# A change to a kernel

A Trainium2 kernel in Tile for eight cores. Each change is traced through the code before it is run; then its result is given, and at the end why.

## The inputs

From the reference program:

~~~python
D_MODEL = 1024
BATCH = 1
SEQ = 512
DEPTH = 2
CTX_LEN = 256
GRID_W = 64
HEAD_DIM = 64
D_MIX = D_MODEL
NA_HEADS = D_MIX // (4 * HEAD_DIM)
NA_WIDTH = NA_HEADS * HEAD_DIM
CONV_CH = D_MIX // 4
WA_HEADS = D_MIX // (2 * HEAD_DIM)
WA_KV_HEADS = WA_HEADS // 4
WA_QW = WA_HEADS * HEAD_DIM
WA_KVW = WA_KV_HEADS * HEAD_DIM
NA_WIN_ROWS = 8
NA_WIN_COLS = 16
CONV_WIDTH = 3
WA_WINDOW = 128
WA_BLOCK = 128
FFN_DIM = 4 * D_MODEL
ROPE_BASE = 10000.0
EPS = 1e-6
NEG_INF = -1e30
IN_SPLITS = (NA_WIDTH, NA_WIDTH, NA_WIDTH, CONV_CH, CONV_CH, CONV_CH, WA_QW, WA_KVW, WA_KVW)
IN_OFF = tuple(int(v) for v in np.cumsum((0,) + IN_SPLITS))
IN_WIDTH = IN_OFF[-1]
kernel_name = "hymba_natten_shortconv_swa_prefix_dit"
_drawn_inputs = setup_float32
def setup_float32(seed: int = 0) -> dict:
    key = jax.random.key(0)
    ks = jax.random.split(key, 21)
    f32 = jnp.float32
    def nrm(k, shape, s):
        return jax.random.normal(k, shape, f32) * s
    return {
        "x": nrm(ks[0], (BATCH, SEQ, D_MODEL), 1.0),
        "c": nrm(ks[1], (BATCH, D_MODEL), 1.0),
        "ctx": nrm(ks[2], (BATCH, CTX_LEN, D_MODEL), 1.0),
        "c_ctx": nrm(ks[3], (D_MODEL,), 1.0),
        "w_mod": nrm(ks[4], (DEPTH, D_MODEL, 6 * D_MODEL), 0.5 * D_MODEL ** -0.5),
        "b_mod": nrm(ks[5], (DEPTH, 6 * D_MODEL), 0.02),
        "g_norm1": 1.0 + nrm(ks[6], (DEPTH, D_MODEL), 0.02),
        "g_norm2": 1.0 + nrm(ks[7], (DEPTH, D_MODEL), 0.02),
        "w_in": nrm(ks[8], (DEPTH, D_MODEL, IN_WIDTH), D_MODEL ** -0.5),
        "na_q_gain": 1.0 + nrm(ks[9], (DEPTH, HEAD_DIM), 0.02),
        "na_k_gain": 1.0 + nrm(ks[10], (DEPTH, HEAD_DIM), 0.02),
        "na_rpb": nrm(ks[11], (DEPTH, NA_HEADS, 2 * NA_WIN_ROWS - 1, 2 * NA_WIN_COLS - 1), 0.1),
        "conv_w": nrm(ks[12], (DEPTH, CONV_WIDTH, CONV_CH), CONV_WIDTH ** -0.5),
        "conv_bias": nrm(ks[13], (DEPTH, CONV_CH), 0.02),
        "wa_q_gain": 1.0 + nrm(ks[14], (DEPTH, HEAD_DIM), 0.02),
        "wa_k_gain": 1.0 + nrm(ks[15], (DEPTH, HEAD_DIM), 0.02),
        "wa_sink": nrm(ks[16], (DEPTH, WA_HEADS), 0.5),
        "g_out": 1.0 + nrm(ks[17], (DEPTH, D_MIX), 0.02),
        "w_o": nrm(ks[18], (DEPTH, D_MIX, D_MODEL), D_MIX ** -0.5),
        "w_fc1": nrm(ks[19], (DEPTH, D_MODEL, FFN_DIM), D_MODEL ** -0.5),
        "w_fc2": nrm(ks[20], (DEPTH, FFN_DIM, D_MODEL), FFN_DIM ** -0.5),
    }
def setup_float32(seed=0):
    import zlib
    import numpy as np
    out = dict(_drawn_inputs(seed))
    spreads = {}
    factors = {'g_norm1': 6.416,
     'g_norm2': 4.627,
     'na_q_gain': 8.0,
     'na_k_gain': 8.0,
     'na_rpb': 8.0,
     'conv_bias': 64.0,
     'wa_q_gain': 8.0,
     'wa_k_gain': 8.0,
     'wa_sink': 8.0,
     'g_out': 6.621}
    for name, (base, spread) in spreads.items():
        noise = np.random.default_rng([zlib.crc32(name.encode()), seed]).standard_normal(out[name].shape)
        drawn = base * np.exp(spread * noise) if base else spread * noise
        out[name] = __import__('jax').numpy.asarray(drawn.astype(out[name].dtype))
    for name, factor in factors.items():
        out[name] = (out[name] * factor).astype(out[name].dtype)
    return out
def setup_inputs():
    return {k: jnp.asarray(v).astype(jnp.bfloat16) for k, v in setup_float32(0).items()}
~~~

## The kernel

This version passes the check below. Parts that the changes do not touch are left out, as marked.

~~~python
import numpy as np
import ml_dtypes
import concourse.bass as bass
from concourse import mybir
A = mybir.AluOpType
AF = mybir.ActivationFunctionType
# ... lines 7 to 12 stand in the diff
EPS = 1e-6
NEG = -1e30
T0 = 32
def input_shard_spec():
    return {
        "x": (None, None, ALL),
        "ctx": (None, None, ALL),
        "g_norm1": (None, ALL),
        "g_norm2": (None, ALL),
        "na_rpb": (None, J4, None, None),
        "conv_w": (None, None, J4),
        "conv_bias": (None, J4),
        "wa_sink": (None, J4),
        "w_o": (None, None, ALL),
# ... lines 27 to 29 left out
def _tables():
    d = np.arange(64)
    inv = 10000.0 ** (-(np.arange(16) / 16.0))
# ... lines 33 to 58 left out
    cs = np.clip(c - 8, 0, 48)
    ok = (c[None] >= cs[:, None]) & (c[None] < cs[:, None] + 16)
    nm = np.where(ok, 0.0, NEG).astype(np.float32)
    nm = np.concatenate([nm, nm])
    eh = np.zeros((31, 128), np.float32)
    eh[np.arange(31), 78 - np.arange(31)] = 1.0
    sel = np.zeros((2, 24, 2, 128), np.float32)
    for p in range(2):
        for r in range(p, 8, 2):
            sel[p, 3 * r, 0, :] = 1.0 / 512
            sel[p, 3 * r + 1, 1, 64:] = 1.0 / 256
            sel[p, 3 * r + 2, 1, :64] = 1.0 / 256
    ind = np.zeros((128, 2, 3), np.float32)
    ind[:, 0, 0] = 1.0
    ind[64:, 1, 1] = 1.0
    ind[:64, 1, 2] = 1.0
    return rope, sq, wm, nm, eh, sel, ind
def kernel(tc, ins, outs):
    nc = tc.nc
    out = outs[0]
# ... lines 79 to 91 stand in the diff
    j_s, p_s, g_s = pid_s // 2, pid_s % 2, pid_s // 4
    p_t = nc.tensor.snap(pid_t % 2)
    t128 = nc.tensor.snap(p_t * 128)
    t256 = nc.tensor.snap(p_t * 256)
    from contextlib import ExitStack
    with ExitStack() as es:
        W = es.enter_context(tc.sbuf_pool(name="weights", bufs=1))
        C = es.enter_context(tc.sbuf_pool(name="consts", bufs=1))
        K = es.enter_context(tc.sbuf_pool(name="keep", bufs=1))
        T = es.enter_context(tc.sbuf_pool(name="tmp", bufs=2))
        PS = es.enter_context(tc.psum_pool(name="ps", bufs=1))
        def b1(name="b1"):
            return PS.tile([128, 512], F32, name=name, tag="b1", bufs=4)
        def b2(name="b2"):
# ... lines 106 to 122 stand in the diff
        load_mod(0, 1)
        load_mod(0, 0)
        adma(out=v1[16:28], in_=ins["b_mod"].rearrange("l (m c) -> (l m) c", m=6)[:, bass.ds(pid_a * 128, 128)])
        adma(out=v1[28:30], in_=ins["g_norm1"][:, :])
        adma(out=v1[30:32], in_=ins["g_norm2"][:, :])
        win = [W.tile([128, 8, 10, 64], BF, name=f"win{l}") for l in range(2)]
        wo = [W.tile([128, 4, 2, 128], BF, name=f"wo{l}") for l in range(2)]
        w1 = [W.tile([128, 8, 512], BF, name=f"w1{l}") for l in range(2)]
        w2 = [W.tile([128, 4, 1024], BF, name=f"w2{l}") for l in range(2)]
        def load_win(l):
            src = ins["w_in"][l].rearrange("(k p) c -> p k c", p=128)
            for b in (1, 2, 0, 3, 4, 5):
                dma(out=win[l][:, :, (7, 1, 2, 9, 6, 8)[b]], in_=src[:, :, bass.ds(j_s * 64 + 256 * b, 64)])
                if b == 1:
                    dma(out=win[l][:, :, 0], in_=src[:, :, bass.ds(g_s * 64 + 2048, 64)])
                if b == 2:
                    dma(out=win[l][:, :, 3], in_=src[:, :, bass.ds(g_s * 64 + 2176, 64)])
                    dma(out=win[l][:, :, 4:6].rearrange("p k a c -> p k (a c)"), in_=src[:, :, bass.ds(j_s * 128 + 1536, 128)])
        def load_wo(l):
            s = ins["w_o"][l]
            dma(out=wo[l][:, :, 0], in_=s[512:1024].rearrange("(j p) c -> p j c", p=128))
            dma(out=wo[l][64:128, :, 1], in_=s[0:256].rearrange("(j p) c -> p j c", p=64))
            dma(out=wo[l][0:64, :, 1], in_=s[256:512].rearrange("(j p) c -> p j c", p=64))
        def load_ffn(l):
# ... lines 147 to 184 stand in the diff
            load_mod(1, m)
# ... lines 186 to 201 stand in the diff
        nc.vector.memset(zmask[:], 0.0)
        xT = [K.tile([128, 256], F32, name=f"xT{c}") for c in range(3)]
        for c in range(3):
            pt = PS.tile([128, 512], F32, name="b1", tag="b1", bufs=4)
            ptb = pt[:].bitcast(BF)
# ... lines 207 to 242 stand in the diff
        nc.tensor.transpose(pvb[:, 0:32], v1[:], identb[0:32, 0:32])
        vT1 = C.tile([128, 32], F32, name="vT1")
        nc.vector.tensor_copy(vT1[:], pvb[:, 0:32])
        cm = C.tile([128, 16], F32, name="cm")
        nc.vector.tensor_scalar(cm[:], vT1[:, 0:16], -80.0, None, A.max)
        nc.scalar.activation(cm[:], cm[:], AF.Exp, scale=-1.0)
        nc.vector.tensor_scalar(cm[:], cm[:], 1.0, None, A.add)
        nc.vector.reciprocal(cm[:], cm[:])
        silu = C.tile([128, 8, 2], HF, name="silu")
        nc.vector.tensor_tensor(silu[:].rearrange("p k c -> p c k"), cm[:].rearrange("p (c k) -> p c k", c=2),
                                vT1[:, 0:16].rearrange("p (c k) -> p c k", c=2), A.mult)
        mod = [C.tile([128, 6, 2], F32, name=f"mod{l}") for l in range(2)]
        amp = [C.tile([128, 2, 2], F32, name=f"amp{l}") for l in range(2)]
        def modulate(l, ms_):
            ps = b1()
            for m in ms_:
                for k in range(8):
                    nc.tensor.matmul(ps[:, 2 * m:2 * m + 2], lhsT=wmod[l][:, k, m], rhs=silu[:, k], start=(k == 0), stop=(k == 7))
            lo, hi = min(ms_), max(ms_) + 1
            nc.vector.tensor_tensor(mod[l][:, lo:hi], ps[:, 2 * lo:2 * hi].rearrange("p (m c) -> p m c", c=2),
                                    vT1[:, 16 + 6 * l + lo:16 + 6 * l + hi].unsqueeze(2).to_broadcast([128, hi - lo, 2]), A.add)
            for n in range(2):
                if 3 * n + 1 in ms_:
# ... lines 266 to 279 stand in the diff
        for l in range(1):
            nc.gpsimd.memset(hc[l][:, :, T0 - 1:T0], 0.0)
            nc.gpsimd.memset(hc[l][:, :, T0 + 256:T0 + 257], 0.0)
# ... lines 283 to 294 stand in the diff
        vT2 = C.tile([128, 18], F32, name="vT2")
# ... lines 296 to 327 stand in the diff
        vx = [K.tile([128, 4, 128], HF, name=f"vx{l}") for l in range(2)]
        def blk(l, k, t):
            return win[l][:, k, 2 * t:2 * t + 2].rearrange("p a c -> p (a c)")
        def proj(l, t, rhs_of, n):
            ps = b1()
            for k in range(8):
                nc.tensor.matmul(ps[:, 0:n], lhsT=blk(l, k, t), rhs=rhs_of(k), start=(k == 0), stop=(k == 7))
            return ps
        def head_norm(ps, n, p0=0):
            rows = slice(p0, 128)
            sq = T.tile([128, 256], BF, name="sqh")
            nc.scalar.activation(sq[rows, 0:n], ps[rows, 0:n], AF.Square)
            pm = b1()
            nc.tensor.matmul(pm[rows, 0:n], lhsT=hmean[rows, p0:128], rhs=sq[rows, 0:n], start=True, stop=True)
            r = T.tile([128, 256], F32, name="rs_h")
            nc.scalar.activation(r[rows, 0:n], pm[rows, 0:n], AF.Ln, bias=eps_t[rows])
            nc.scalar.activation(r[rows, 0:n], r[rows, 0:n], AF.Exp, scale=-0.5)
            return r
        def scaled(dst, ps, gain, r, n, p0=0):
            nc.vector.scalar_tensor_tensor(dst, ps[p0:128, 0:n], gain, r[p0:128, 0:n], A.mult, A.mult)
        def rope(ps, r, gain, tab, dsts):
            qn = T.tile([128, 256], HF, name="qn")
# ... lines 350 to 358 left out
        def kv(l, c):
            h, base = (hc[l], T0) if c == 0 else (hx[l], T0 + 256 * (c - 1))
            ps = proj(l, 0, lambda k: h[:, k, base:base + 256], 256)
            r = head_norm(ps, 256)
            gain = vT2[:, 6 + l:7 + l]
            if c == 0:
                scaled(kTc[l][:], ps, gain, r, 256)
            else:
                rope(ps, r, gain, rk[:, :, 256 * (c - 1):256 * c], [(kTx[l][:, 256 * (c - 1):256 * c], 0, 128)])
            pv_ = b1()
            for t in range(2):
                for k in range(8):
                    nc.tensor.matmul(pv_[:, 128 * t:128 * t + 128], lhsT=h[:, k, base + 128 * t:base + 128 * t + 128], rhs=blk(l, k, 1), start=(k == 0), stop=(k == 7))
            dst = vc[l][:, 0:2] if c == 0 else vx[l][:, 2 * (c - 1):2 * c]
            nc.scalar.copy(dst, pv_[:, 0:256].rearrange("p (t c) -> p t c", t=2))
        def qconv(l, is_x):
            if is_x:
                n, h, off = 256, hx[l], t256
            else:
                n, h, off = 128, hc[l], t128
            qw = T.tile([64, 2, 256], HF, name="qw")
            ps = proj(l, 2, lambda k: h[:, k, bass.ds(off + T0, n)], n)
            r = head_norm(ps, n)
            gain = vT2[:, 4 + l:5 + l]
            if is_x:
                rope(ps, r, gain, rq, [(qw[:, 0, :], 0, 64), (qw[:, 1, :], 64, 64)])
            else:
                for hh in range(2):
                    s = slice(64 * hh, 64 * hh + 64)
# ... lines 388 to 394 stand in the diff
            hi = slice(0, 64)
            nc.scalar.copy(cx[hi, 0:n + 2], ps5[64:128, 0:n + 2])
            u = T.tile([128, 258], F32, name="cu", bufs=1)
            nc.vector.tensor_tensor(u[hi, 0:n + 2], ps5[hi, 0:n + 2], cx[hi, 0:n + 2], A.mult)
            y = T.tile([128, 256], F32, name="cy", bufs=1)
            cw = lambda t: vT2[hi, 10 + 3 * l + t:11 + 3 * l + t]
            nc.vector.tensor_scalar(y[hi, 0:n], u[hi, 0:n], cw(0), vT2[hi, 16 + l:17 + l], A.mult, A.add)
            for t in (1, 2):
                nc.vector.scalar_tensor_tensor(y[hi, 0:n], u[hi, t:t + n], cw(t), y[hi, 0:n], A.mult, A.add)
# ... lines 404 to 409 stand in the diff
            nc.vector.tensor_tensor_reduce(out=ms[:, 0:nk], in0=S[:, 0:nk], in1=mask, scale=1.0,
                                           scalar=sink_ap if sink_ap is not None else -3.0e38, op0=A.add, op1=A.max, accum_out=m[:])
            n = nk
            if sink_ap is not None:
                nc.vector.tensor_copy(ms[:, nk:nk + 1], sink_ap)
                n = nk + 1
            nm_ = T.tile([128, 1], F32, name="negm", bufs=4)
            nc.vector.tensor_scalar(nm_[:], m[:], -1.0, None, A.mult)
            P = T.tile([128, 776], HF, name="P", tag="P", bufs=2)
            s = T.tile([128, 1], F32, name="ssum", bufs=4)
            nc.scalar.activation(P[:, 0:n], ms[:, 0:n], AF.Exp, bias=nm_[:], accum_out=s[:])
            rc = T.tile([128, 1], F32, name="rcp", bufs=4)
            nc.vector.reciprocal(rc[:], s[:])
            nc.vector.tensor_scalar(P[:, 0:nk], P[:, 0:nk], rc[:], None, A.mult)
            pt = b1("pt")
            ptb = pt[:].bitcast(HF)
            for kt in range(nk // 128):
                nc.tensor.transpose(ptb[:, 128 * kt:128 * kt + 128], P[:, 128 * kt:128 * kt + 128], ident)
            return ptb[:, 0:nk].rearrange("p (k q) -> p k q", q=128)
        def attention(l, is_x, qw, qn, o2):
            ni = 2 if is_x else 1
            nq = 128 * ni
            kW = 5 if is_x else 2
            kN = 6 if is_x else 2
            ptw = T.tile([128, 5, 2, 256], HF, name="ptw", bufs=1)
            ptn = T.tile([128, 6, 256], HF, name="ptn", bufs=1)
            wr, nr = slice(0, 64), slice(64, 128)
            for i in range(ni):
                S = b2()
                lq = qn[nr, 128 * i:128 * i + 128]
                nc.tensor.matmul(S[:, 0:256], lhsT=lq, rhs=kTc[l][nr, :], start=True, stop=True)
                if is_x:
                    nc.tensor.matmul(S[:, 256:512], lhsT=lq, rhs=kTx[l][nr, 0:256], start=True, stop=True)
                    nc.tensor.matmul(S[:, 512:768], lhsT=lq, rhs=kTx[l][nr, 256:512], start=True, stop=True)
                pt = softmax_block(S, 128 * kN, nbias[:, l, i, 0:128 * kN], None, "n")
                nc.vector.tensor_copy(ptn[:, 0:kN, 128 * i:128 * i + 128], pt)
            for h in range(2):
                for i in range(ni):
                    S = b2()
                    lq = qw[:, h, 128 * i:128 * i + 128]
                    nc.tensor.matmul(S[:, 0:256], lhsT=lq, rhs=kTc[l][wr, :], start=True, stop=True)
                    if is_x:
                        nc.tensor.matmul(S[:, 256:512], lhsT=lq, rhs=kTx[l][wr, bass.ds(t128, 256)], start=True, stop=True)
                        nc.tensor.matmul(S[:, 512:640], lhsT=lq, rhs=kTx[l][wr, bass.ds(t128 + 256, 128)], start=True, stop=True)
                    pt = softmax_block(S, 128 * kW, wm[:, i, 0:128 * kW], sink[:, 2 * l + h:2 * l + h + 1], "w")
                    nc.scalar.copy(ptw[:, 0:kW, h, 128 * i:128 * i + 128], pt)
            po = b1("po")
            for kt in range(kN):
                lv = vc[l][:, kt, 0:64] if kt < 2 else vx[l][:, kt - 2, 0:64]
                nc.tensor.matmul(po[64:128, 0:nq], lhsT=lv, rhs=ptn[:, kt, 0:nq], start=(kt == 0), stop=(kt == kN - 1))
            nc.vector.tensor_copy(o2[64:128, 0:nq], po[64:128, 0:nq])
            pw = b1("pw")
            pwv = pw[0:64, 0:2 * nq].rearrange("p (h q) -> p h q", h=2)
            for kt in range(kW):
                if kt < 2:
                    lv = vc[l][:, kt, 64:128]
                else:
                    lv = vx[l][:, bass.ds(p_t + (kt - 2), 1), 64:128].rearrange("p o c -> p (o c)")
                nc.tensor.matmul(pwv, lhsT=lv, rhs=ptw[:, kt, :, 0:nq], start=(kt == 0), stop=(kt == kW - 1))
            o1 = T.tile([128, 256], F32, name="o1")
# ... lines 470 to 476 stand in the diff
            sq = T.tile([128, 2, 256], BF, name="sqo", bufs=1)
            nc.scalar.activation(sq[:, 0, 0:n], o1[:, 0:n], AF.Square)
            nc.scalar.activation(sq[:, 1, 0:n], o2[:, 0:n], AF.Square)
# ... lines 480 to 489 stand in the diff
                nc.tensor.matmul(pm[:, t * n:t * n + n], lhsT=sel[:, t], rhs=sg[:], start=True, stop=True)
            r = T.tile([128, 512], F32, name="rs_o", bufs=1)
            nc.scalar.activation(r[:, 0:2 * n], pm[:, 0:2 * n], AF.Ln, bias=eps_t[:])
            nc.scalar.activation(r[:, 0:2 * n], r[:, 0:2 * n], AF.Exp, scale=-0.5)
            op = T.tile([128, 512], HF, name="op", bufs=1)
            nc.vector.scalar_tensor_tensor(op[:, 0:n], o1[:, 0:n], vT2[:, l:l + 1], r[:, 0:n], A.mult, A.mult)
            nc.vector.scalar_tensor_tensor(op[:, n:2 * n], o2[:, 0:n], vT2[:, 2 + l:3 + l], r[:, n:2 * n], A.mult, A.mult)
            dst = ox[l] if is_x else oc
            gather(dst[:], op[:, 0:2 * n], "R p f -> S p R f")
        def w_o(l, c):
            ps = b1()
            if c == 0:
                for hf in range(2):
                    for j in range(4):
                        for t in range(2):
                            nc.tensor.matmul(ps[:, 128 * hf:128 * hf + 128], lhsT=wo[l][:, j, t], rhs=oc[:, 2 * j + hf, 128 * t:128 * t + 128],
                                             start=(j == 0 and t == 0), stop=(j == 3 and t == 1))
            else:
                for j in range(4):
                    for t in range(2):
                        nc.tensor.matmul(ps[:, 0:256], lhsT=wo[l][:, j, t], rhs=ox[l][:, 2 * j + c - 1, 256 * t:256 * t + 256],
# ... lines 511 to 534 stand in the diff
                for m in range(4):
                    for k in range(4):
                        nc.tensor.matmul(ps[:, 256 * m:256 * m + 256], lhsT=w2[l][:, k, 512 * hf + 128 * m:512 * hf + 128 * m + 128], rhs=hm[:, k], start=(k == 0), stop=(k == 3))
                    if m % 2 == 1:
                        d = y[:, 4 * hf + m - 1:4 * hf + m + 1].rearrange("p a b -> p (a b)")
                        s_ = ps[:, 256 * (m - 1):256 * (m + 1)]
                        if m == 1:
# ... lines 542 to 591 stand in the diff
            ffn_out(1, c)
            xb = T.tile([128, 256], BF, name="xb")
            nc.vector.tensor_copy(xb[:], xT[c][:])
            pt = b1("pt")
            ptb = pt[:].bitcast(BF)
            for t in range(2):
                nc.tensor.transpose(ptb[:, 128 * t:128 * t + 128], xb[:, 128 * t:128 * t + 128], identb)
            xt = T.tile([128, 2, 128], BF, name="xt")
            nc.vector.tensor_copy(xt[:].rearrange("p t c -> p (t c)"), ptb[:, 0:256])
            fin = K.tile([128, 2, 8, 128], BF, name="fin", tag="ya", bufs=2)
            gather(fin[:], xt[:], "R p t c -> S p t R c")
            dma(out=out[0, 256 * (c - 1):256 * c].rearrange("(t p) c -> p t c", p=128), in_=fin[:].rearrange("p t r c -> p t (r c)"))
~~~

## The check

Each version is built for the chip and then run in the instruction-level simulator with its race detector on. The run must end, and the outputs must be finite and agree with the reference within bounds. A version can fail by a data race, a semaphore race, a deadlock, NaN or inf, wrong values, a read of memory that it has not written, or a refusal by the build. The simulator fills memory that was never written with NaN and refuses most reads of bytes that still belong to an earlier tile. Tile gives a tile its slot at its first write; tiles of one tag take their slots in the order in which the code first writes them, while other ready work may be reordered; a deadlock over slots is found when the kernel is built. The race detector takes semaphore waits and drains, with what follows from them, as order. Queue order serves between TensorE's matmuls and transposes, except in the row-tile case below; on another engine it does not order a compute instruction's write after an earlier compute instruction's read, whatever the distance. It also counts as data races, when nothing orders them, two engines on one PSUM bank and 32-partition quadrant, reads included; two matmuls from different row tiles of one tiling mode into one bank and quadrant; and two Pool instructions in which different Q7 cores both read or both write the same 16 partitions, the cores being counted from each operand's start partition. A wait on an engine's compute instruction covers its earlier compute instructions. Most reads of SBUF or PSUM bytes last written under another tensor's name are refused, padding included.

## Change 1, to the kernel above

~~~diff
--- before.py
+++ after.py
@@ -7,6 +7,7 @@
 BF = mybir.dt.bfloat16
 F32 = mybir.dt.float32
 HF = mybir.dt.float16
+FR = mybir.dt.float32r
 ALL = ("core_a", "core_b", "hbm")
 J4 = ("core_a", "core_b")
 GROUPS = [list(range(8))]
@@ -79,13 +80,18 @@
     rope_np, sq_np, wm_np, nm_np, eh_np, sel_np, ind_np = _tables()
     bf = lambda a: np.ascontiguousarray(a).astype(ml_dtypes.bfloat16)
     hf = lambda a: np.ascontiguousarray(a).astype(np.float16)
-    sq_d = nc.inline_tensor(hf(sq_np), "c_sq")
+    cn = np.zeros((128, 584), np.uint16)
+    cn[:, 0:384] = hf(sq_np.reshape(128, 384)).view(np.uint16)
+    cn[:, 384:390] = bf(ind_np.reshape(128, 6)).view(np.uint16)
+    cn[:, 390:454] = bf(nm_np).view(np.uint16)
+    cn[0:31, 454:582] = bf(eh_np).view(np.uint16)
+    off = np.zeros((128, 2), np.float32)
+    off[0, 1] = off[1, 0] = -30000.0
+    cn[:, 582:584] = bf(off).view(np.uint16)
+    cn_d = nc.inline_tensor(cn.view(ml_dtypes.bfloat16), "c_small")
     rope_d = nc.inline_tensor(hf(rope_np), "c_rope")
     wm_d = nc.inline_tensor(bf(wm_np), "c_wm")
-    nm_d = nc.inline_tensor(bf(nm_np), "c_nm")
-    eh_d = nc.inline_tensor(bf(eh_np), "c_eh")
     sel_d = nc.inline_tensor(np.ascontiguousarray(sel_np), "c_sel")
-    ind_d = nc.inline_tensor(bf(ind_np), "c_ind")
     pid_s = nc.sync.partition_id()
     pid_a = nc.scalar.partition_id()
     pid_t = nc.tensor.partition_id()
@@ -106,17 +112,21 @@
             return PS.tile([128, 1024], F32, name=name, tag="b2", bufs=2)
         dma = nc.sync.dma_start
         nc.scalar.preload_act_table_set("natural_log_exp_and_others")
-        sqc = C.tile([128, 3, 128], HF, name="sqc")
+        cs = C.tile([128, 584], BF, name="cs")
         xin = T.tile([128, 6, 128], BF, name="xin", tag="P", bufs=2)
         v1 = C.tile([32, 128], BF, name="v1")
         v2 = C.tile([18, 128], BF, name="v2")
         nc.gpsimd.memset(v2[:], 0.0)
+        adma = nc.scalar.dma_start
         dma(out=xin[:, 2:6], in_=ins["x"][0].rearrange("(t p) c -> p t c", p=128))
         dma(out=xin[:, 0:2], in_=ins["ctx"][0].rearrange("(t p) c -> p t c", p=128))
-        adma = nc.scalar.dma_start
+        adma(out=cs[:], in_=cn_d[:, :])
         adma(out=v1[0:8], in_=ins["c"].rearrange("o (k p) -> (o k) p", p=128))
         adma(out=v1[8:16], in_=ins["c_ctx"].rearrange("(k p) -> k p", p=128))
-        adma(out=sqc[:], in_=sq_d[:, :, :])
+        sqc = cs[:, 0:384].bitcast(HF).rearrange("p (a c) -> p a c", a=3)
+        ind = cs[:, 384:390].rearrange("p (a c) -> p a c", a=2)
+        nm = cs[:, 390:454]
+        eh = cs[0:31, 454:582]
         wmod = [W.tile([128, 8, 6, 128], BF, name="wmod", tag="wmod") for l in range(2)]
         def load_mod(l, m):
             dma(out=wmod[l][:, :, m], in_=ins["w_mod"][l].rearrange("(k p) c -> p k c", p=128)[:, :, bass.ds(pid_s * 128 + m * 1024, 128)])
@@ -147,38 +157,31 @@
             dma(out=w1[l][:], in_=ins["w_fc1"][l].rearrange("(k p) c -> p k c", p=128))
             dma(out=w2[l][:], in_=ins["w_fc2"][l].rearrange("(k p) c -> p k c", p=128))
         load_win(0)
-        j_a, p_a = pid_a // 2, pid_a % 2
-        adma(out=v2[0:2], in_=ins["g_out"][:, bass.ds(j_a * 128 + 512, 128)])
-        adma(out=v2[2:4, 64:128], in_=ins["g_out"][:, bass.ds(j_a * 64, 64)])
-        adma(out=v2[2:4, 0:64], in_=ins["g_out"][:, bass.ds(j_a * 64 + 256, 64)])
-        adma(out=v2[4:6, 0:64], in_=ins["wa_q_gain"][:, :])
-        adma(out=v2[4:6, 64:128], in_=ins["wa_q_gain"][:, :])
-        adma(out=v2[6:8, 64:128], in_=ins["na_k_gain"][:, :])
-        adma(out=v2[6:8, 0:64], in_=ins["wa_k_gain"][:, :])
-        adma(out=v2[8:10, 64:128], in_=ins["na_q_gain"][:, :])
-        adma(out=v2[10:16, 0:64], in_=ins["conv_w"].rearrange("l t c -> (l t) c"))
-        adma(out=v2[16:18, 0:64], in_=ins["conv_bias"][:, :])
-        sink_b = C.tile([128, 4], BF, name="sink_b")
-        adma(out=sink_b[:], in_=ins["wa_sink"].rearrange("l h -> (l h)").partition_broadcast(128))
-        ind = C.tile([128, 2, 3], BF, name="ind")
-        adma(out=ind[:], in_=ind_d[:, :, :])
-        sel = C.tile([24, 2, 128], F32, name="sel")
-        adma(out=sel[:], in_=sel_d[bass.ds(p_a, 1)].rearrange("o r t c -> (o r) t c"))
-        rpb_in = C.tile([22, 31], BF, name="rpb_in")
-        for l in range(2):
-            adma(out=rpb_in[11 * l:11 * l + 11], in_=ins["na_rpb"][l, 0][bass.ds(4 - p_a * 4, 11), :])
-        eh = C.tile([31, 128], BF, name="eh")
-        adma(out=eh[:], in_=eh_d[:, :])
-        nm = C.tile([128, 64], BF, name="nm")
-        adma(out=nm[:], in_=nm_d[:, :])
-        for m in range(2, 6):
-            load_mod(0, m)
+        dma(out=v2[0:2], in_=ins["g_out"][:, bass.ds(j_s * 128 + 512, 128)])
+        dma(out=v2[2:4, 64:128], in_=ins["g_out"][:, bass.ds(j_s * 64, 64)])
+        dma(out=v2[2:4, 0:64], in_=ins["g_out"][:, bass.ds(j_s * 64 + 256, 64)])
+        dma(out=v2[4:6, 0:64], in_=ins["wa_q_gain"][:, :])
+        dma(out=v2[4:6, 64:128], in_=ins["wa_q_gain"][:, :])
+        dma(out=v2[6:8, 64:128], in_=ins["na_k_gain"][:, :])
+        dma(out=v2[6:8, 0:64], in_=ins["wa_k_gain"][:, :])
+        dma(out=v2[8:10, 64:128], in_=ins["na_q_gain"][:, :])
+        dma(out=v2[10:16, 0:64], in_=ins["conv_w"].rearrange("l t c -> (l t) c"))
+        dma(out=v2[16:18, 0:64], in_=ins["conv_bias"][:, :])
         rk = C.tile([128, 2, 512], HF, name="rk")
         dma(out=rk[:], in_=rope_d[0].rearrange("a p t -> p a t"))
         rq = C.tile([128, 2, 256], HF, name="rq")
         dma(out=rq[:], in_=rope_d[1].rearrange("a p t -> p a t")[:, :, bass.ds(p_s * 256, 256)])
         wm = C.tile([128, 2, 640], BF, name="wm")
         dma(out=wm[:], in_=wm_d[bass.ds(p_s, 1)].rearrange("o q i k -> (o q) i k"))
+        rpb_in = C.tile([22, 31], BF, name="rpb_in")
+        for l in range(2):
+            dma(out=rpb_in[11 * l:11 * l + 11], in_=ins["na_rpb"][l, 0][bass.ds(4 - p_s * 4, 11), :])
+        sink_b = C.tile([128, 4], BF, name="sink_b")
+        dma(out=sink_b[:], in_=ins["wa_sink"].rearrange("l h -> (l h)").partition_broadcast(128))
+        sel_f = T.tile([24, 2, 128], F32, name="sel_f", tag="sto", bufs=1)
+        dma(out=sel_f[:], in_=sel_d[bass.ds(p_s, 1)].rearrange("o r t c -> (o r) t c"))
+        for m in range(2, 6):
+            load_mod(0, m)
         load_wo(0)
         load_ffn(0)
         for m in range(6):
@@ -186,16 +189,18 @@
         load_win(1)
         load_wo(1)
         load_ffn(1)
-        ident, rot, hmean = sqc[:, 0], sqc[:, 1], sqc[:, 2]
+        ident, rot, hmean = sqc[:, 0, :], sqc[:, 1, :], sqc[:, 2, :]
         identb = C.tile([128, 128], BF, name="identb")
         nc.vector.tensor_copy(identb[:], ident)
         identb = identb[:]
+        offs = C.tile([2, 2], F32, name="offs")
+        nc.vector.tensor_copy(offs[:], cs[0:2, 582:584])
         hmean = C.tile([128, 128], BF, name="hmeanb")
-        nc.vector.tensor_copy(hmean[:], sqc[:, 2])
+        nc.vector.tensor_copy(hmean[:], sqc[:, 2, :])
         eps_t = C.tile([128, 1], F32, name="eps_t")
         nc.vector.memset(eps_t[:], EPS)
-        o8 = C.tile([8, 128], F32, name="o8")
-        nc.vector.memset(o8[:], 1.0 / 1024)
+        o8 = C.tile([8, 128], FR, name="o8")
+        nc.vector.memset(o8[:].bitcast(F32), 1.0 / 1024)
         ones = C.tile([128, 1], BF, name="ones")
         nc.vector.memset(ones[:], 1.0)
         zmask = C.tile([128, 256], BF, name="zmask")
@@ -207,36 +212,38 @@
             for t in range(2):
                 nc.tensor.transpose(ptb[:, t * 128:(t + 1) * 128], xin[:, 2 * c + t], identb)
             nc.vector.tensor_copy(xT[c][:], ptb[:, 0:256])
-        def rstd_of(ps_ap, shape, name, p0=0, pn=128):
-            r = T.tile([128] + shape, F32, name=name)
-            v = r[p0:p0 + pn]
-            nc.scalar.activation(v, ps_ap, AF.Ln, bias=eps_t[p0:p0 + pn])
-            nc.scalar.activation(v, v, AF.Exp, scale=-0.5)
-            return r
-        uid = [0]
         def gather(dst, src, pattern):
             with tc.collective(replica_groups=GROUPS, shared_outs=[dst], sems=1) as cc:
                 (recv,) = cc.sems
                 kw = {"rearrange": pattern} if "S" in pattern.split("->")[0] else {"repeat": pattern}
                 inc = cc.remote_dma_broadcast_einops(dst, src, remote_sem=recv, **kw)
                 cc.wait_inc(recv, inc, acquire=[dst])
-        def stats(chunks, tag):
+        def send_stats(chunks):
             n = len(chunks)
-            st = T.tile([1, 256], F32, name="st") if n == 1 else T.tile([1, 768], F32, name="st3", tag="ms", bufs=2)
+            st = T.tile([1, 256], FR, name="st") if n == 1 else T.tile([1, 768], FR, name="st3", tag="ms", bufs=2)
             for i, c in enumerate(chunks):
                 sq = T.tile([128, 256], BF, name="sq")
                 nc.scalar.activation(sq[:], xT[c][:], AF.Square)
                 ps = b1()
                 nc.tensor.matmul(ps[0:1, 0:256], lhsT=ones[:], rhs=sq[:], start=True, stop=True)
                 nc.vector.tensor_copy(st[:, i * 256:(i + 1) * 256], ps[0:1, 0:256])
-            uid[0] += 1
-            sg = K.tile([8, 256 * n], F32, name=f"sg{n}", tag=f"sg{n}", bufs=4 if n == 1 else 1)
+            sg = K.tile([8, 256 * n], FR, name="sg", tag="sg" if n == 1 else "h2", bufs=4 if n == 1 else 3)
             gather(sg[:], st[:, 0:256 * n], "R p f -> S (R p) f")
+            return sg
+        def log_ms(sg, i):
+            ps = b1()
+            nc.tensor.matmul(ps[:, 0:256], lhsT=o8[:], rhs=sg[:, i * 256:(i + 1) * 256], start=True, stop=True)
+            r = T.tile([128, 256], F32, name="ln_x")
+            nc.scalar.activation(r[:], ps[:, 0:256], AF.Ln, bias=eps_t[:])
+            return r
+        def stats(chunks):
+            sg = send_stats(chunks)
             res = []
-            for i, c in enumerate(chunks):
-                ps = b1()
-                nc.tensor.matmul(ps[:, 0:256], lhsT=o8[:], rhs=sg[:, i * 256:(i + 1) * 256], start=True, stop=True)
-                res.append(rstd_of(ps[:, 0:256], [256], "rs_x"))
+            for i in range(len(chunks)):
+                r = log_ms(sg, i)
+                rs = T.tile([128, 256], F32, name="rs_x")
+                nc.scalar.activation(rs[:], r[:], AF.Exp, scale=-0.5)
+                res.append(rs)
             return res
         pv = b1()
         pvb = pv[:].bitcast(BF)
@@ -266,14 +273,14 @@
                     nc.vector.tensor_scalar(amp[l][:, n], mod[l][:, 3 * n + 1], 1.0, vT1[:, 28 + 2 * n + l:29 + 2 * n + l], A.add, A.mult)
         def cond(c):
             return 1 if c == 0 else 0
-        def make_h(l, n, c, rs):
+        def make_h(l, c, rs):
             t = T.tile([128, 256], F32, name="hpre")
             k = cond(c)
-            nc.vector.scalar_tensor_tensor(t[:], xT[c][:], amp[l][:, n, k:k + 1], rs[:, 0:256], A.mult, A.mult)
+            nc.vector.scalar_tensor_tensor(t[:], xT[c][:], amp[l][:, 0, k:k + 1], rs[:], A.mult, A.mult)
             h = T.tile([128, 256], HF, name="hown", bufs=3)
-            nc.vector.tensor_scalar(h[:], t[:], mod[l][:, 3 * n, k:k + 1], None, A.add)
+            nc.vector.tensor_scalar(h[:], t[:], mod[l][:, 0, k:k + 1], None, A.add)
             return h
-        rs0 = stats([0, 1, 2], "a")
+        rs0 = stats([1, 2, 0])
         modulate(0, [0, 1])
         hc = [K.tile([128, 8, 320], HF, name="hc")] * 2
         hx = [K.tile([128, 8, 576], HF, name="hx")] * 2
@@ -283,12 +290,11 @@
             nc.gpsimd.memset(hx[l][:, :, T0 - 1:T0], 0.0)
             nc.gpsimd.memset(hx[l][:, :, T0 + 512:T0 + 513], 0.0)
         def send_h1(l, c, rs):
-            h = make_h(l, 0, c, rs)
+            h = make_h(l, c, rs)
             dst = hc[l][:, :, T0:T0 + 256] if c == 0 else hx[l][:, :, T0 + 256 * (c - 1):T0 + 256 * c]
             gather(dst, h[:], "R p f -> S p R f")
-        for c in range(3):
-            send_h1(0, c, rs0[c])
-        modulate(0, [2, 3, 4, 5])
+        for i, c in enumerate((1, 2, 0)):
+            send_h1(0, c, rs0[i])
         pv2 = b1()
         pv2b = pv2[:].bitcast(BF)
         nc.tensor.transpose(pv2b[:, 0:18], v2[:], identb[0:18, 0:18])
@@ -296,32 +302,10 @@
         nc.vector.tensor_copy(vT2[:], pv2b[:, 0:18])
         nc.vector.tensor_scalar(vT2[:, 4:6], vT2[:, 4:6], 0.125, None, A.mult)
         nc.vector.tensor_scalar(vT2[:, 8:10], vT2[:, 8:10], 0.125, None, A.mult)
+        sel = C.tile([24, 2, 128], FR, name="sel")
+        nc.vector.tensor_copy(sel[:], sel_f[:])
         sink = C.tile([128, 4], F32, name="sink")
         nc.vector.tensor_copy(sink[:], sink_b[:])
-        prp = b1()
-        prpb = prp[:].bitcast(BF)
-        nc.tensor.transpose(prpb[0:31, 0:22], rpb_in[:], identb[0:22, 0:22])
-        rpbT = C.tile([31, 22], BF, name="rpbT")
-        nc.vector.tensor_copy(rpbT[:], prpb[0:31, 0:22])
-        tz = T.tile([128, 2, 12, 64], BF, name="tz", tag="ms", bufs=2)
-        nc.gpsimd.memset(tz[:], 0.0)
-        for g in range(4):
-            ps = b1()
-            for kk in range(16):
-                kc = 16 * g + kk
-                for a in range(2):
-                    nc.tensor.matmul(ps[64 * a:64 * a + 64, kk * 22:kk * 22 + 22], lhsT=eh[:, 63 - kc:127 - kc], rhs=rpbT[:], start=True, stop=True)
-            for a in range(2):
-                h_ = slice(64 * a, 64 * a + 64)
-                nc.vector.tensor_tensor(
-                    tz[h_, :, a:a + 11, 16 * g:16 * g + 16],
-                    ps[h_, 0:352].rearrange("p (k l s) -> p l s k", k=16, l=2),
-                    nm[h_, 16 * g:16 * g + 16].unsqueeze(1).unsqueeze(1).to_broadcast([64, 2, 11, 16]), A.add)
-        nbias = C.tile([128, 2, 2, 768], BF, name="nbias")
-        for l in range(2):
-            for i in range(2):
-                nc.gpsimd.memset(nbias[:, l, i, 0:256], 0.0)
-                nc.gpsimd.tensor_copy(nbias[:, l, i, 256:768], tz[:, l, 3 - 2 * i:11 - 2 * i, :].rearrange("p s k -> p (s k)"))
         kTc = [K.tile([128, 256], HF, name=f"kTc{l}") for l in range(2)]
         kTx = [K.tile([128, 512], HF, name=f"kTx{l}") for l in range(2)]
         vc = [K.tile([128, 2, 128], HF, name=f"vc{l}") for l in range(2)]
@@ -388,7 +372,7 @@
                     nc.vector.scalar_tensor_tensor(qw[:, hh, 0:n], ps[s, 0:n], gain[s], r[s, 0:n], A.mult, A.mult)
             ps4 = proj(l, 3, lambda k: h[:, k, bass.ds(off + T0, n)], n)
             r4 = head_norm(ps4, n, 64)
-            qn = T.tile([128, 256], HF, name="qna")
+            qn = T.tile([128, 256], HF, name="qna", bufs=1)
             scaled(qn[64:128, 0:n], ps4, vT2[64:128, 8 + l:9 + l], r4, n, 64)
             ps5 = proj(l, 4, lambda k: h[:, k, bass.ds(off + (T0 - 1), n + 2)], n + 2)
             cx = T.tile([128, 258], F32, name="cx", bufs=1)
@@ -404,6 +388,30 @@
             o2 = T.tile([128, 256], F32, name="o2")
             nc.vector.tensor_tensor(o2[hi, 0:n], ps4[hi, 0:n], y[hi, 0:n], A.mult)
             return qw, qn, o2
+        nbias = C.tile([128, 2, 2, 768], BF, name="nbias")
+        def na_bias():
+            prp = b1()
+            prpb = prp[:].bitcast(BF)
+            nc.tensor.transpose(prpb[0:31, 0:22], rpb_in[:], identb[0:22, 0:22])
+            rpbT = C.tile([31, 22], BF, name="rpbT")
+            nc.vector.tensor_copy(rpbT[:], prpb[0:31, 0:22])
+            tz = T.tile([128, 2, 12, 64], BF, name="tz", tag="ms", bufs=2)
+            for g in range(4):
+                ps = b1()
+                for kk in range(16):
+                    kc = 16 * g + kk
+                    for a in range(2):
+                        nc.tensor.matmul(ps[64 * a:64 * a + 64, kk * 22:kk * 22 + 22], lhsT=eh[:, 63 - kc:127 - kc], rhs=rpbT[:], start=True, stop=True)
+                for a in range(2):
+                    h_ = slice(64 * a, 64 * a + 64)
+                    nc.vector.tensor_tensor(
+                        tz[h_, :, a:a + 11, 16 * g:16 * g + 16],
+                        ps[h_, 0:352].rearrange("p (k l s) -> p l s k", k=16, l=2),
+                        nm[h_, 16 * g:16 * g + 16].unsqueeze(1).unsqueeze(1).to_broadcast([64, 2, 11, 16]), A.add)
+            for l in range(2):
+                for i in range(2):
+                    nc.gpsimd.memset(nbias[:, l, i, 0:256], 0.0)
+                    nc.gpsimd.tensor_copy(nbias[:, l, i, 256:768], tz[:, l, 3 - 2 * i:11 - 2 * i, :].rearrange("p s k -> p (s k)"))
         def softmax_block(S, nk, mask, sink_ap, name):
             ms = T.tile([128, 776], F32, name="ms", tag="ms", bufs=2)
             m = T.tile([128, 1], F32, name="m", bufs=4)
@@ -470,7 +478,7 @@
             for h in range(2):
                 nc.vector.tensor_copy(o1[64 * h:64 * h + 64, 0:nq], pwv[:, h])
             return o1
-        oc = K.tile([128, 8, 256], HF, name="oc")
+        oc = K.tile([128, 8, 256], HF, name="oc", tag="ya", bufs=2)
         ox = [K.tile([128, 8, 512], HF, name="ox")] * 2
         def mix_send(l, is_x, o1, o2):
             n = 256 if is_x else 128
@@ -480,10 +488,9 @@
             ps = b1()
             for t in range(2):
                 nc.tensor.matmul(ps[0:3, 0:n], lhsT=ind[:, t], rhs=sq[:, t, 0:n], start=(t == 0), stop=(t == 1))
-            st = T.tile([3, 256], F32, name="sto", bufs=1)
+            st = T.tile([3, 256], FR, name="sto", tag="sto", bufs=1)
             nc.vector.tensor_copy(st[:, 0:n], ps[0:3, 0:n])
-            uid[0] += 1
-            sg = K.tile([24, n], F32, name="sgo", tag=f"sgo{n}")
+            sg = K.tile([24, n], FR, name="sgo", tag=f"sgo{n}")
             gather(sg[:], st[:, 0:n], "R p f -> S (R p) f")
             pm = b1()
             for t in range(2):
@@ -511,24 +518,42 @@
                                          start=(j == 0 and t == 0), stop=(j == 3 and t == 1))
             k = cond(c)
             nc.vector.scalar_tensor_tensor(xT[c][:], ps[:, 0:256], mod[l][:, 2, k:k + 1], xT[c][:], A.mult, A.add)
-        h2 = {}
-        def send_h2(l, c):
-            (rs,) = stats([c], "b")
-            h = make_h(l, 1, c, rs)
-            h2[l, c] = K.tile([128, 8, 256], HF, name="h2", bufs=3)
-            gather(h2[l, c][:], h[:], "R p f -> S p R f")
+        h2, rs2, inv = {}, {}, {}
+        def send_z(l, c):
+            k = cond(c)
+            z = T.tile([128, 256], BF, name="z")
+            nc.vector.tensor_scalar(z[:], xT[c][:], amp[l][:, 1, k:k + 1], None, A.mult)
+            h2[l, c] = K.tile([128, 8, 256], BF, name="h2", tag="h2", bufs=3)
+            gather(h2[l, c][:], z[:], "R p f -> S p R f")
+            sg = send_stats([c])
+            r = log_ms(sg, 0)
+            inv[l, c] = T.tile([2, 256], BF, name="inv")
+            nc.scalar.activation(inv[l, c][:], r[0:2], AF.Exp, scale=0.5, bias=offs[:, k:k + 1])
+            rs2[l, c] = T.tile([128, 256], F32, name="rs2", bufs=3)
+            nc.scalar.activation(rs2[l, c][:], r[:], AF.Exp, scale=-1.0)
+        b1r = [C.tile([2, 512], HF, name=f"b1r{l}") for l in range(2)]
+        def ffn_bias(l):
+            s2 = T.tile([128, 2], HF, name="s2")
+            nc.vector.tensor_copy(s2[:], mod[l][:, 3])
+            s2g = K.tile([128, 8, 2], HF, name="s2g")
+            gather(s2g[:], s2[:], "R p f -> S p R f")
+            ps = b1()
+            for k in range(8):
+                nc.tensor.matmul(ps[0:2, :], lhsT=s2g[:, k], rhs=w1[l][:, k], start=(k == 0), stop=(k == 7))
+            nc.vector.tensor_copy(b1r[l][:], ps[0:2, :])
         ya = {}
         def ffn(l, c):
             hh = h2[l, c]
-            hm = T.tile([128, 4, 256], BF, name="hm")
+            hm = T.tile([128, 4, 256], BF, name="hm", bufs=1)
             ps = b2()
             for m in range(4):
                 for k in range(8):
-                    nc.tensor.matmul(ps[:, 256 * m:256 * m + 256], lhsT=w1[l][:, k, 128 * m:128 * m + 128], rhs=hh[:, k], start=(k == 0), stop=(k == 7))
+                    nc.tensor.matmul(ps[:, 256 * m:256 * m + 256], lhsT=w1[l][:, k, 128 * m:128 * m + 128], rhs=hh[:, k], start=(k == 0), stop=False)
+                nc.tensor.matmul(ps[:, 256 * m:256 * m + 256], lhsT=b1r[l][:, 128 * m:128 * m + 128], rhs=inv[l, c][:], start=False, stop=True)
                 if m % 2 == 1:
-                    rl = T.tile([128, 512], HF, name="rl")
+                    rl = T.tile([128, 512], BF, name="rl")
                     nc.scalar.activation(rl[:], ps[:, 256 * (m - 1):256 * (m + 1)], AF.Relu)
-                    nc.vector.tensor_tensor(hm[:, m - 1:m + 1].rearrange("p a b -> p (a b)"), rl[:], rl[:], A.mult)
+                    nc.vector.scalar_tensor_tensor(hm[:, m - 1:m + 1].rearrange("p a b -> p (a b)"), ps[:, 256 * (m - 1):256 * (m + 1)], 0.0, rl[:], A.max, A.mult)
             y = T.tile([128, 8, 256], BF, name="ypart", bufs=1)
             for hf in range(2):
                 ps = b2()
@@ -542,50 +567,54 @@
                             nc.scalar.copy(d, s_)
                         else:
                             nc.vector.tensor_copy(d, s_)
-            ya[l, c] = K.tile([128, 8, 256], BF, name="ya", bufs=2)
+            ya[l, c] = K.tile([128, 8, 256], BF, name="ya", tag="ya", bufs=2)
             gather(ya[l, c][:], y[:], "R p S f -> S p R f")
         def ffn_out(l, c):
             ps = b1()
             for r in range(8):
                 nc.tensor.matmul(ps[:, 0:256], lhsT=identb, rhs=ya[l, c][:, r], start=(r == 0), stop=(r == 7))
             k = cond(c)
-            nc.vector.scalar_tensor_tensor(xT[c][:], ps[:, 0:256], mod[l][:, 5, k:k + 1], xT[c][:], A.mult, A.add)
-        kv(0, 0)
-        qw, qn, o2 = qconv(0, False)
-        o1 = attention(0, False, qw, qn, o2)
+            t = T.tile([128, 256], F32, name="hpre")
+            nc.vector.scalar_tensor_tensor(t[:], ps[:, 0:256], mod[l][:, 5, k:k + 1], rs2[l, c][:], A.mult, A.mult)
+            nc.vector.tensor_tensor(xT[c][:], xT[c][:], t[:], A.add)
         kv(0, 1)
         kv(0, 2)
         xq = qconv(0, True)
-        mix_send(0, False, o1, o2)
-        w_o(0, 0)
-        send_h2(0, 0)
+        kv(0, 0)
+        na_bias()
         xo1 = attention(0, True, *xq)
-        ffn(0, 0)
         mix_send(0, True, xo1, xq[2])
-        ffn_out(0, 0)
-        modulate(1, [0, 1, 2, 3, 4, 5])
-        (rs,) = stats([0], "c")
+        modulate(0, [2, 3, 4, 5])
         for c in (1, 2):
             w_o(0, c)
-            send_h2(0, c)
-        send_h1(1, 0, rs)
-        ffn(0, 1)
-        kv(1, 0)
-        ffn_out(0, 1)
-        (rs,) = stats([1], "c")
-        send_h1(1, 1, rs)
-        ffn(0, 2)
+            send_z(0, c)
+        ffn_bias(0)
+        for c in (1, 2):
+            ffn(0, c)
+        cq = qconv(0, False)
+        co1 = attention(0, False, *cq)
+        mix_send(0, False, co1, cq[2])
+        w_o(0, 0)
+        send_z(0, 0)
+        modulate(1, [0, 1, 2, 3, 4, 5])
+        ffn_bias(1)
+        for c in (1, 2):
+            ffn_out(0, c)
+            (rs,) = stats([c])
+            send_h1(1, c, rs)
+        ffn(0, 0)
         kv(1, 1)
-        ffn_out(0, 2)
-        (rs,) = stats([2], "c")
-        send_h1(1, 2, rs)
         kv(1, 2)
         xq = qconv(1, True)
+        ffn_out(0, 0)
+        (rs,) = stats([0])
+        send_h1(1, 0, rs)
+        kv(1, 0)
         xo1 = attention(1, True, *xq)
         mix_send(1, True, xo1, xq[2])
         for c in (1, 2):
             w_o(1, c)
-            send_h2(1, c)
+            send_z(1, c)
         for c in (1, 2):
             ffn(1, c)
         for c in (1, 2):
~~~

### Trace

1. Hunks in order.
 - Constants: `FR` is added; `c_sq`, `c_nm`, `c_eh`, `c_ind` become one table `cn` [128, 584], with a pair of offsets in columns 582:584.
 - `cs` replaces four tiles and is loaded on the scalar queue; `sqc`, `ind`, `nm`, `eh` become views of it.
 - `v2`, `sink_b`, `rpb_in`, `sel` loads move to the sync queue; `sel_f` is a T tile of tag "sto", bufs=1.
 - `offs` [2, 2] is new; `o8` becomes FR.
 - `stats` splits into `send_stats`, `log_ms`, `stats`; `sg` uses tag "sg" (4) or "h2" (3).
 - `make_h` loses `n`; the first stats run in the order 1, 2, 0.
 - The bias build moves into `na_bias`, without the memset of `tz`; `qna` gets bufs=1.
 - `oc` moves to tag "ya", bufs=2 in K; `st` in `mix_send` becomes FR, tag "sto".
 - `send_h2` becomes `send_z`, `inv`, `rs2`; `ffn_bias` and `b1r` are new; `ffn` gets a two-row matmul and `hm` bufs=1; `ffn_out` multiplies by `rs2`.
 - The main order changes: x chunks of layer 0 go first, ctx later.

2. `cn` columns. 384 + 6 + 64 + 128 + 2 = 584. `ind` 384:390, `nm` 390:454, `eh` `cs[0:31, 454:582]`, offsets `cs[0:2, 582:584]`. Each view lies within the one DMA `adma(out=cs[:], in_=cn_d[:, :])`. The fp16 part is a bitcast of equal element size. This closes.

3. `tz` without memset. Does a read reach unwritten bytes? Writes for a=0 cover s 0..10 on partitions 0:64, for a=1 s 1..11 on 64:128; g = 0..3 cover k 0..63. Reads are `3 - 2 * i:11 - 2 * i`: i=0 gives 3..10, i=1 gives 1..8. Both lie inside 1..10, which both halves write. Closed.

4. `sel_f` and tag "sto". `sel_f` is 2·128·4 = 1024 B per partition and `st` is 256·4 = 1024 B. `sel_f` is first written by a DMA, read once by `nc.vector.tensor_copy(sel[:], sel_f[:])`, and only then needed by `mix_send`. Its copy waits for no later tile. Closed.

5. FR operands. `o8` with `sg` and `sel` with `sg` are FR on both sides. `st` is written by a Vector copy into FR, `o8` through an F32 bitcast. The gather sends FR to FR. The Trainium skill says that a float32r destination always casts in a DMA and that a cast is SWDGE only; it does not say how the remote broadcast treats this, and the helper's issuing engine is not printed. This remains an open risk of a refusal.

6. The new arithmetic in `send_z` and `ffn`. `z = x·amp`; the true input is z·rs + shift. `ffn` computes W·z + b·inv, with inv = exp(0.5·ln ms) = 1/rs, so the sum is the true value over rs. Squaring after Relu leaves a factor rs², which `rs2` = exp(-ln ms) restores in `ffn_out`. Row selection: `b1r` row 0 holds cond 0, row 1 cond 1; offs[0, 1] = offs[1, 0] = -30000 sends the wrong row to exp(-30000) = 0. For k=0 row 0 survives. `max(ps, 0)·relu(ps)` is the square. The first matmul has start=True, the two-row one `start=False, stop=True` on the same 256 columns, after them on the TensorE queue. Values close.

7. Rotating tags other than "ya". h2: `sg` for three chunks, then h2(0,1), h2(0,2), h2(0,0), h2(1,1), h2(1,2). The fourth, h2(0,0), needs the `sg`, read by `log_ms` at the start. The fifth needs h2(0,1), read by ffn(0, 1), earlier in code. `inv` has two slots: inv(0,0) needs inv(0,1), read by ffn(0, 1), also earlier. `rs2` has three: rs2(1,1) needs rs2(0,1), last read in ffn_out(0, 1), earlier. `s2g` has one: the second call needs the matmuls of the first. `qna` has one: qconv(0, False) needs the reads of attention(0, True), earlier. All close.

8. Tag "ya", two slots in K. `oc` is created early, but the slot is given at its first write, which is `gather(dst[:], op[:, 0:2 * n], ...)` with `dst = ox[l] if is_x else oc`, so in `mix_send(0, False, ...)`. The first writes in code order are:
 - ffn(0, 1): ya(0,1), slot 1.
 - ffn(0, 2): ya(0,2), slot 2.
 - mix_send(0, False): oc, third.
 - ffn(0, 0): ya(0,0), fourth; then ya(1,1), ya(1,2), and the two `fin`.
 Which read frees slot 1 or 2? The only reader of `ya[l, c]` is `ffn_out`, by `rhs=ya[l, c][:, r]`. The calls ffn_out(0, 1) and ffn_out(0, 2) stand in the loop `for c in (1, 2): ffn_out(0, c)` that follows mix_send(0, False), w_o(0, 0), send_z(0, 0), modulate(1, ...) and ffn_bias(1). So when oc asks for its slot, both holders are released only by later code.

9. Could the scheduler run ffn_out(0, 1) ahead of oc's gather? Its data, ya(0,1), rs2(0,1), xT[1], identb and mod[0], do not depend on oc. Its PSUM tile is `ps = b1()`, tag "b1", four slots, and tiles of that tag are first written in code order. Between the two stands `w_o(0, 0)`, whose `ps = b1()` is first written by `nc.tensor.matmul(ps[:, 128 * hf:128 * hf + 128], lhsT=wo[l][:, j, t], rhs=oc[:, 2 * j + hf, ...])`, which reads oc. So:
 - the gather of oc waits for the release of ya(0,1) or ya(0,2);
 - that release waits for the matmuls of ffn_out(0, 1) or ffn_out(0, 2);
 - those first-write a b1 tile that comes after the b1 tile of w_o(0, 0);
 - that tile's first matmul waits for oc.
 The cycle is closed. More b1 slots would not help, since the order itself blocks. The b1 tiles of send_stats([0]), log_ms, modulate(1) and ffn_bias(1) stand between as well; those of send_z hang on the result of w_o(0, 0).

10. Was the old form free of this? `oc` had its own tag, and in the old order mix_send(0, False) preceded every ffn. In the new one oc shares a tag with two live tiles. For `fin` the order is harmless: ffn_out(1, 1) reads ya(1,1) before the first `fin` is written.

11. Remaining places. `ffn_out`'s `hpre` shares a T tag with `make_h`; both are short-lived. `hc` and `hx` are each one tile for both layers; the layer-1 sends come after the layer-0 projections in code. Nothing further opens.

12. Weighing. The cycle of steps 8 and 9 rests on printed lines and does not depend on the schedule; the build's slot assignment meets it before any simulation. The FR gather of step 5 is only a possible refusal. The forecast is a deadlock over the slots of "ya", found when the kernel is built.

Verdict before the run: it deadlocks (chance of passing: 4 in 100).

### Result

The version deadlocked.

~~~text
concourse.bass_interp.DeadlockException: Deadlock detected!
Tile oc_354 (needed by I-1322, InstRemoteDMABroadcastHostgenTriggerAnt from kernel.py::216) is waiting for a slot of tag 'ya' of pool 'keep' (bufs=2); all of that tag's slots are held by ya_1086, ya_1174.
If the tiles on a line above must be live at the same time, raise bufs= for their tag or give some of them another tag.
Core 0, ins I-1324, InstRemoteDMABroadcastHostgenTriggerAnt from kernel.py::219 deadlocked waiting for instruction I-1322, InstRemoteDMABroadcastHostgenTriggerAnt from kernel.py::216 to complete in instruction I-1324
Core 0, ins I-1325, InstRemoteWaitInc from kernel.py::220 deadlocked waiting for instruction I-1324, InstRemoteDMABroadcastHostgenTriggerAnt from kernel.py::219 to complete in instruction I-1325
Core 0, ins I-1325, InstRemoteWaitInc from kernel.py::220 deadlocked waiting for instruction I-1322, InstRemoteDMABroadcastHostgenTriggerAnt from kernel.py::216 to start in instruction I-1325
Core 0, ins I-1327, InstMatmult from kernel.py::512 deadlocked waiting for instruction I-1325, InstRemoteWaitInc from kernel.py::220 to complete in instruction I-1327
Core 0, ins I-1328, InstMatmult from kernel.py::512 deadlocked waiting for instruction I-1325, InstRemoteWaitInc from kernel.py::220 to complete in instruction I-1328
Core 0, ins I-1328, InstMatmult from kernel.py::512 deadlocked waiting for instruction I-1327, InstMatmult from kernel.py::512 to start in instruction I-1328
Core 0, ins I-1329, InstMatmult from kernel.py::512 deadlocked waiting for instruction I-1328, InstMatmult from kernel.py::512 to start in instruction I-1329
Core 0, ins 
~~~

## Trying a fix

Steps 8 and 9 found this: oc_354 is the `oc` gather, ya_1086 and ya_1174 are ya(0,1) and ya(0,2), bufs=2, and line 512 is the blocked `w_o(0, 0)`. A repair needs a slot freed by earlier code; tag "h2" offers one of equal size.

~~~diff
--- before.py
+++ after.py
@@ -479,5 +479,5 @@
                 nc.vector.tensor_copy(o1[64 * h:64 * h + 64, 0:nq], pwv[:, h])
             return o1
-        oc = K.tile([128, 8, 256], HF, name="oc", tag="ya", bufs=2)
+        oc = K.tile([128, 8, 256], HF, name="oc", tag="h2", bufs=3)
         ox = [K.tile([128, 8, 512], HF, name="ox")] * 2
         def mix_send(l, is_x, o1, o2):
~~~

In "h2" the first writes become three-chunk `sg`, h2(0,1), h2(0,2), `oc`, h2(0,0), h2(1,1), h2(1,2). Each from the fourth on finds a slot whose last reader stands earlier in the code. "ya" keeps only the tiles that `ffn_out` or the output frees in order. Each slot stays 4096 bytes, so space does not grow. Values, races and the later layer-1 code have not been run yet; that hidden fault is the main risk. Chance of passing: 77 in 100.

The patched version passed the check.

The pass confirms that `oc` fits under "h2" and that the later code, values and races, in the patched version are sound for the check; it was not run on a chip. The patch cures the fault and keeps `oc` in shared space. It gives up some slack: h2(0,0) no longer takes the slot of the three-chunk `sg`, and waits instead for the matmuls of `ffn(0, 1)` or `ffn(0, 2)`.

## Why change 1 failed

Tile gives a slot at a tile's first write and keeps the first writes of one tag in code order, so the build cannot order a tile whose slot is freed only by reads that themselves wait for that tile. The rule comes from Tile's slot assignment. Before the change `oc` had its own tag, and its exchange stood before every `ffn`, so no live `ya` tile could hold its slot.

On a chip. The build stops while the instructions are being ordered, so no program exists and nothing reaches a chip.

The trace in hindsight. The forecast was right. Steps 8 and 9 decided it: the order of first writes under "ya", then the "b1" order that stops `ffn_out` from overtaking `w_o(0, 0)`. Both hold.

Step 5 rested on an unprinted helper: "This remains an open risk of a refusal". The patched version leaves the FR gathers as they were, so the build accepts them. It also keeps the arithmetic of step 6 and agrees with the reference within the bounds.

To carry over. When a tile joins a tag that others use, list that tag's first writes in code order and check that the last read of the slot being reused comes before the write that reuses it, or does not wait for that write in any way, such as through data or through the order of first writes of any tag.
